# A change to a kernel

A Trainium2 kernel in Tile for eight cores. Each change is traced through the code before it is run; then its result is given, and at the end why.

## The inputs

From the reference program:

~~~python
D_MODEL = 1024
BATCH = 1
SEQ = 256
DEPTH = 2
N_A_LAYERS = max(1, DEPTH // 2)
N_B_LAYERS = DEPTH - N_A_LAYERS
D_RNN = D_MODEL
N_RG_BLOCKS = 8
RG_BW = D_RNN // N_RG_BLOCKS
CONV_WIDTH = 4
RG_C = 8.0
N_HEADS = 8
HEAD_DIM = 128
D_ATTN = N_HEADS * HEAD_DIM
MOBA_BLOCK = 256
MOBA_TOPK = 3
Q_CHUNK = 64
ROPE_THETA = 10000.0
EPS = 1e-6
NEG_INF = -1e30
kernel_name = "hawk_moba_yoco_hybrid"
_drawn_inputs = setup_float32
def setup_float32(seed: int = 0) -> dict:
    key = jax.random.key(0)
    ks = jax.random.split(key, 24)
    f32 = jnp.float32
    nA, nB = N_A_LAYERS, N_B_LAYERS
    def nrm(k, shape, scale):
        return jax.random.normal(k, shape, f32) * scale
    x = jax.random.normal(ks[0], (BATCH, SEQ, D_MODEL), f32)
    a_norm = 1.0 + nrm(ks[1], (nA, D_MODEL), 0.02)
    a_in_w = nrm(ks[2], (nA, D_MODEL, 2 * D_RNN), D_MODEL ** -0.5)
    a_conv_w = nrm(ks[3], (nA, CONV_WIDTH, D_RNN), CONV_WIDTH ** -0.5)
    a_conv_b = nrm(ks[4], (nA, D_RNN), 0.02)
    a_r_w = nrm(ks[5], (nA, N_RG_BLOCKS, RG_BW, RG_BW), RG_BW ** -0.5)
    a_r_b = nrm(ks[6], (nA, D_RNN), 0.02)
    a_i_w = nrm(ks[7], (nA, N_RG_BLOCKS, RG_BW, RG_BW), RG_BW ** -0.5)
    a_i_b = nrm(ks[8], (nA, D_RNN), 0.02)
    a_c = jax.random.uniform(ks[9], (nA, D_RNN), f32, 0.9, 0.999)
    a_base = a_c ** (1.0 / RG_C)
    a_lambda = jnp.log(a_base) - jnp.log1p(-a_base)
    a_out_w = nrm(ks[10], (nA, D_RNN, D_MODEL), D_RNN ** -0.5)
    kv_norm = 1.0 + nrm(ks[11], (D_MODEL,), 0.02)
    kv_w = nrm(ks[12], (D_MODEL, 2 * D_ATTN), D_MODEL ** -0.5)
    k_norm = 1.0 + nrm(ks[13], (HEAD_DIM,), 0.02)
    b_norm = 1.0 + nrm(ks[14], (nB, D_MODEL), 0.02)
    b_in_w = nrm(ks[15], (nB, D_MODEL, 2 * D_ATTN), D_MODEL ** -0.5)
    q_norm = 1.0 + nrm(ks[16], (nB, HEAD_DIM), 0.02)
    b_out_w = nrm(ks[17], (nB, D_ATTN, D_MODEL), D_ATTN ** -0.5)
    return {"x": x, "a_norm": a_norm, "a_in_w": a_in_w, "a_conv_w": a_conv_w, "a_conv_b": a_conv_b,
            "a_r_w": a_r_w, "a_r_b": a_r_b, "a_i_w": a_i_w, "a_i_b": a_i_b, "a_lambda": a_lambda,
            "a_out_w": a_out_w, "kv_norm": kv_norm, "kv_w": kv_w, "k_norm": k_norm,
            "b_norm": b_norm, "b_in_w": b_in_w, "q_norm": q_norm, "b_out_w": b_out_w}
def setup_float32(seed=0):
    import zlib
    import numpy as np
    out = dict(_drawn_inputs(seed))
    spreads = {}
    factors = {'a_norm': 6.02,
     'a_r_b': 8.0,
     'a_i_b': 8.0,
     'kv_norm': 8.0,
     'k_norm': 8.0,
     'b_norm': 8.0,
     'q_norm': 8.0}
    for name, (base, spread) in spreads.items():
        noise = np.random.default_rng([zlib.crc32(name.encode()), seed]).standard_normal(out[name].shape)
        drawn = base * np.exp(spread * noise) if base else spread * noise
        out[name] = __import__('jax').numpy.asarray(drawn.astype(out[name].dtype))
    for name, factor in factors.items():
        out[name] = (out[name] * factor).astype(out[name].dtype)
    return out
def setup_inputs():
    return {k: jnp.asarray(v).astype(jnp.bfloat16) for k, v in setup_float32(0).items()}
~~~

## The kernel

This version passes the check below.

~~~python
import math
import numpy as np
import concourse.bass as bass
from concourse import mybir
BF = mybir.dt.bfloat16
HF = mybir.dt.float16
F32 = mybir.dt.float32
AF = mybir.ActivationFunctionType
ALU = mybir.AluOpType
P = 128
EPS = 1e-6
NEG = -1e30
RG_C = 8.0
SYNC = mybir.DependencyInfo(mybir.DependencyClass.Sync, mybir.DependencyReason.DATA)
def input_shard_spec():
    c = ("core_a", "core_b", "hbm")
    return {
        "a_conv_w": (None, None, c),
        "a_conv_b": (None, c),
        "a_r_w": (None, c, None, None),
        "a_r_b": (None, c),
        "a_i_w": (None, c, None, None),
        "a_i_b": (None, c),
        "a_lambda": (None, c),
        "a_out_w": (None, None, c),
        "b_out_w": (None, None, c),
    }
def rope_table():
    half = 64
    inv = 10000.0 ** (-np.arange(half, dtype=np.float32) / np.float32(half))
    ang = inv[:, None].astype(np.float32) * np.arange(256, dtype=np.float32)[None, :]
    ang = np.concatenate([ang, ang], axis=0)
    return np.stack([np.cos(ang), np.sin(ang)], axis=1).astype(np.float16)
def kernel(tc, ins, outs):
    nc = tc.nc
    tab_d = nc.inline_tensor(rope_table(), name="rope_tab")
    with tc.tile_pool(name="sb", bufs=1) as sb, tc.tile_pool(
        name="ps", bufs=1, space=bass.MemoryType.PSUM
    ) as pp:
        with tc.manual_schedule():
            body(tc, nc, ins, outs[0], tab_d, sb, pp)
def body(tc, nc, ins, out, tab_d, sb, pp):
    def ps(bank, shape, dt=F32):
        return pp.tile(shape, dt, name="ps_" + bank, tag=bank)
    def st(shape, dt, name):
        return sb.tile(shape, dt, name=name)
    V, S, G, PE, SY = nc.vector, nc.scalar, nc.gpsimd, nc.tensor, nc.sync
    x = ins["x"]
    y = [st([P, P], HF, f"y{t}") for t in range(2)]
    yg = [st([P, 8, P], HF, f"yg{t}") for t in range(2)]
    x2b = [st([P, P], HF, f"x2b{t}") for t in range(2)]
    x2g = [st([P, 8, P], HF, f"x2g{t}") for t in range(2)]
    og = [st([P, m], HF, f"og{i}") for i, m in enumerate((P, 64, 64))]
    ogg = [st([P, 8, m], HF, f"ogg{i}") for i, m in enumerate((P, 64, 64))]
    ob = [st([m, P], BF, f"ob{i}") for i, m in enumerate((P, 64, 64))]
    obg = [st([m, 8, P], BF, f"obg{i}") for i, m in enumerate((P, 64, 64))]
    bufs = yg + x2g + ogg + obg
    xt = [st([P, 1024], BF, f"x{t}") for t in range(2)]
    wA = st([P, 2, 8, P], BF, "wA")
    prmA = st([8, P], BF, "prmA")
    prmT = st([4, P], BF, "prmT")
    prmL = st([1, P], BF, "prmL")
    prmB = st([3, P], BF, "prmB")
    prmC = st([18, P], BF, "prmC")
    rw = st([P, 2, P], BF, "rw")
    wAo = st([P, 8, P], BF, "wAo")
    wBo = st([P, 8, P], BF, "wBo")
    W4r = st([P, 4, 8, P], BF, "W4r")
    W4 = st([P, 4, 8, P], HF, "W4")
    tab = st([P, 2, 256], HF, "tab")
    wa_src = ins["a_in_w"][0].rearrange("(k p) n -> p k n", p=P)
    kv_src = ins["kv_w"].rearrange("(k p) n -> p k n", p=P)
    b_src = ins["b_in_w"][0].rearrange("(k p) n -> p k n", p=P)
    ident = st([P, P], BF, "ident")
    mask = st([P, P], BF, "mask")
    rot = st([P, P], BF, "rot")
    idh = st([P, P], HF, "idh")
    ones = st([P, P], BF, "ones")
    onef = st([P, 1], F32, "onef")
    epsb = st([P, 1], F32, "epsb")
    eps2 = st([P, 1], F32, "eps2")
    xbn = st([P, 4 + 256], HF, "xbn")
    wrm = st([P, 512], BF, "wrm")
    G.dma_start(prmA[:], ins["a_norm"][0].rearrange("(k p) -> k p", p=P))
    for h in range(2):
        hs_ = slice(512 * h, 512 * h + 512)
        SY.dma_start(xt[0][:, hs_], x[0, 0:P, hs_])
    SY.dma_start(xt[1][:], x[0, P : 2 * P, :])
    S.preload_act_table_set("natural_log_exp_and_others")
    acol = S.partition_id() * P
    for h in range(2):
        ks = slice(4 * h, 4 * h + 4)
        S.dma_start(wA[:, 0, ks], wa_src[:, ks, bass.ds(acol, P)])
    SY.dma_start(prmT[:], ins["a_conv_w"][0])
    col = SY.partition_id() * P
    SY.dma_start(rw[:, 0], ins["a_r_w"][0, 0])
    SY.dma_start(wA[:, 1, 0:4], wa_src[:, 0:4, bass.ds(col + 1024, P)])
    SY.dma_start(rw[:, 1], ins["a_i_w"][0, 0])
    SY.dma_start(wA[:, 1, 4:8], wa_src[:, 4:8, bass.ds(col + 1024, P)])
    SY.dma_start(W4r[:, 0], kv_src[:, :, bass.ds(col, P)])
    SY.dma_start(prmC[0:8], ins["kv_norm"].rearrange("(k p) -> k p", p=P))
    SY.dma_start(prmC[8:16], ins["b_norm"][0].rearrange("(k p) -> k p", p=P))
    SY.dma_start(prmC[16:17], ins["k_norm"][:].unsqueeze(0))
    SY.dma_start(prmC[17:18], ins["q_norm"][:, :])
    SY.dma_start(tab[:], tab_d[:, :, :])
    SY.dma_start(W4r[:, 1], b_src[:, :, bass.ds(col, P)])
    SY.dma_start(wAo[:], ins["a_out_w"][0].rearrange("(k p) n -> p k n", p=P))
    SY.dma_start(W4r[:, 2], b_src[:, :, bass.ds(col + 1024, P)])
    G.memset(ident[:], 0.0)
    G.affine_select(
        ident[:], ident[:], pattern=[[-1, P]], base=0, channel_multiplier=1,
        compare_op=ALU.not_equal, fill=1.0,
    )
    G.dma_start(prmL[:], ins["a_lambda"][:, :])
    for row, nm in enumerate(("a_conv_b", "a_r_b", "a_i_b")):
        G.dma_start(prmB[row : row + 1], ins[nm][:, :])
    G.memset(mask[:], 0.0)
    G.affine_select(
        mask[:], mask[:], pattern=[[-1, P]], base=0, channel_multiplier=1,
        compare_op=ALU.is_ge, fill=NEG,
    )
    G.memset(rot[:], 0.0)
    G.affine_select(
        rot[:], rot[:], pattern=[[-1, P]], base=-64, channel_multiplier=1,
        compare_op=ALU.not_equal, fill=-1.0,
    )
    G.affine_select(
        rot[:], rot[:], pattern=[[-1, P]], base=64, channel_multiplier=1,
        compare_op=ALU.not_equal, fill=1.0,
    )
    identf = st([P, P], F32, "identf")
    V.memset(ones[:], 1.0)
    V.memset(wrm[:], 0.0)
    V.memset(onef[:], 1.0)
    V.memset(epsb[:], EPS)
    V.memset(eps2[:], EPS * EPS)
    V.memset(xbn[:, 0:4], 0.0)
    V.tensor_copy(idh[:], ident[:])
    V.tensor_copy(identf[:], ident[:])
    wps = ps("h", [P, 512])
    def warm(n, w=512):
        for _ in range(n):
            PE.matmul(wps[:, 0:w], ones[:], wrm[:, 0:w], start=True, stop=True)
    warm(4)
    an = st([P, 8], BF, "an")
    xT = st([P, 8, 2, P], HF, "xT")
    ss = st([P, 3], F32, "ss")
    junk = st([P, 1024], BF, "junk")
    xp = [[ps("bcde"[2 * t + h], [P, 4, P], BF) for h in range(2)] for t in range(2)]
    for k in range(8):
        PE.transpose(xp[0][k // 4][:, k % 4], xt[0][:, k * P : (k + 1) * P], ident[:])
        if k == 3:
            anp = ps("a", [P, 8], BF)
            PE.transpose(anp[:], prmA[:], ident[0:8, 0:8])
    for k in range(8):
        PE.transpose(xp[1][k // 4][:, k % 4], xt[1][:, k * P : (k + 1) * P], ident[:])
    prT = ps("f", [P, 4], BF)
    PE.transpose(prT[:], prmT[:], ident[0:4, 0:4])
    def evac(t, h):
        ks = slice(4 * h, 4 * h + 4)
        V.tensor_tensor(
            xT[:, ks, t], xp[t][h][:], an[:, ks].unsqueeze(2).to_broadcast([P, 4, P]), ALU.mult
        )
    taps = st([P, 4], F32, "taps")
    rwk = st([P, 3, 4, P], HF, "rwk")
    V.tensor_copy(an[:], anp[:])
    evac(0, 0)
    evac(0, 1)
    S.activation(junk[:, 0:512], xt[0][:, 0:512], AF.Square, accum_out=ss[:, 0:1])
    S.activation(junk[:, 512:1024], xt[0][:, 512:1024], AF.Square, accum_out=ss[:, 2:3])
    S.activation(junk[:], xt[1][:], AF.Square, accum_out=ss[:, 1:2])
    evac(1, 0)
    V.tensor_copy(taps[:], prT[:])
    evac(1, 1)
    for k in range(4):
        G.tensor_scalar(rwk[:, 2, k], ident[:], taps[:, k : k + 1], None, ALU.mult)
    ssb = ps("a", [P, 2, P])
    for t, cols in ((0, (0, 2)), (1, (1,))):
        for c in cols:
            PE.matmul(
                ssb[:, t], ss[:, c : c + 1].to_broadcast([P, P]), identf[:],
                start=c == cols[0], stop=c == cols[-1],
            )
    lam_ps = ps("b", [P, 1], BF)
    PE.transpose(lam_ps[:], prmL[:], ident[0:1, 0:1])
    rbc = st([P, 2, P], F32, "rbc")
    S.activation(rbc[:], ssb[:], AF.Ln, scale=1.0 / 1024, bias=epsb[:])
    S.activation(rbc[:], rbc[:], AF.Exp, scale=-0.5)
    xb_ps = ps("g", [P, 2, P])
    for t in range(2):
        for k in range(8):
            PE.matmul(xb_ps[:, t], wA[:, 0, k], xT[:, k, t], start=k == 0, stop=k == 7)
    prB = ps("f", [P, 3], BF)
    PE.transpose(prB[:], prmB[:], ident[0:3, 0:3])
    for k in range(2):
        V.tensor_scalar(rwk[:, 0, k], rw[:, 0], taps[:, k : k + 1], None, ALU.mult)
    lam = st([P, 1], F32, "lam")
    lr = st([P, 1], F32, "lr")
    sp4 = st([P, 1], F32, "sp4")
    sm4 = st([P, 1], F32, "sm4")
    V.tensor_scalar(lr[:], lam_ps[:], -RG_C / 2, 0.0, ALU.mult, ALU.max)
    V.scalar_tensor_tensor(lam[:], lr[:], 4 / RG_C, lam_ps[:], ALU.mult, ALU.add)
    S.activation(lam[:], lam[:], AF.Exp, scale=-1.0)
    S.activation(lam[:], lam[:], AF.Ln, bias=1.0)
    S.preload_act_table_set("exp_and_others")
    V.tensor_tensor(
        xbn[:, 4:260].rearrange("p (t f) -> p t f", t=2), xb_ps[:], rbc[:], ALU.mult
    )
    for k in range(2, 4):
        V.tensor_scalar(rwk[:, 0, k], rw[:, 0], taps[:, k : k + 1], None, ALU.mult)
    prh = st([P, 1], BF, "prh")
    rib = st([P, 3], F32, "rib")
    V.tensor_copy(prh[:], prB[:, 0:1])
    V.tensor_copy(rib[:], prB[:])
    V.scalar_tensor_tensor(sp4[:], lam[:], RG_C / 2, lr[:], ALU.mult, ALU.add)
    V.tensor_scalar(sm4[:], sp4[:], -1.0, None, ALU.mult)
    g_ps = ps("d", [P, 2, P])
    ri_ps = ps("b", [P, 256])
    ii_ps = ps("c", [P, 256])
    cv_ps = ps("e", [P, 256])
    gb_ps = ps("a", [P, 2])
    for k in range(4):
        PE.matmul(g_ps[:], wA[:, 1, k], xT[:, k], start=k == 0, stop=False)
    for k in range(4):
        PE.matmul(ri_ps[:], rwk[:, 0, k], xbn[:, 1 + k : 257 + k], start=k == 0, stop=k == 3)
    for g in range(2):
        PE.matmul(gb_ps[:, g : g + 1], rw[:, g], prh[:], start=True, stop=True)
    gb = st([P, 2], F32, "gb")
    V.tensor_tensor(gb[:], gb_ps[:], rib[:, 1:3], ALU.add)
    V.tensor_scalar(gb[:], gb[:], 0.5, None, ALU.mult)
    for k in range(4):
        V.tensor_scalar(rwk[:, 1, k], rw[:, 1], taps[:, k : k + 1], None, ALU.mult)
    for k in range(4):
        PE.matmul(ii_ps[:], rwk[:, 1, k], xbn[:, 1 + k : 257 + k], start=k == 0, stop=k == 3)
    for k in range(4, 8):
        PE.matmul(g_ps[:], wA[:, 1, k], xT[:, k], start=False, stop=k == 7)
    for k in range(4):
        PE.matmul(cv_ps[:], rwk[:, 2, k], xbn[:, 1 + k : 257 + k], start=k == 0, stop=k == 3)
    prC = ps("f", [P, 18], BF)
    PE.transpose(prC[:], prmC[:], ident[0:18, 0:18])
    with tc.collective(
        replica_groups=[list(range(8))], shared_outs=[b[:] for b in bufs], sems=10
    ) as cc:
        def gather(i, dst, src):
            inc = cc.remote_dma_broadcast_einops(
                dst[:], src[:], remote_sem=cc.sems[i], repeat="R p f -> S p R f"
            )
            cc.wait_inc(cc.sems[i], inc, acquire=[dst[:]])
        gn = st([P, 2, P], F32, "gn")
        tr = st([P, 256], F32, "tr")
        a = st([P, 256], F32, "a")
        tl = st([P, 256], F32, "tl")
        w = st([P, 256], F32, "w")
        ti = st([P, 256], F32, "ti")
        tg = st([P, 2, P], F32, "tg")
        bt = st([P, 256], F32, "bt")
        hs = st([P, 256], F32, "hs")
        S.activation(tr[:], ri_ps[:], AF.Tanh, bias=gb[:, 0:1], scale=0.5)
        S.activation(a[:], tr[:], AF.Exp, bias=sm4[:], scale=sm4[:])
        S.activation(tl[:], tr[:], AF.Tanh, bias=sp4[:], scale=sp4[:])
        S.activation(ti[:], ii_ps[:], AF.Tanh, bias=gb[:, 1:2], scale=0.5)
        V.tensor_tensor(gn[:], g_ps[:], rbc[:], ALU.mult)
        S.activation(tg[:], gn[:], AF.Tanh, scale=0.5)
        S.preload_act_table_set("sqrt_and_others")
        V.tensor_tensor(w[:], a[:], a[:], ALU.mult)
        V.scalar_tensor_tensor(w[:], w[:], 1.0, tl[:], ALU.add, ALU.mult)
        for t in range(2):
            tt = slice(t * P, (t + 1) * P)
            S.activation(w[:, tt], w[:, tt], AF.Sqrt, scale=1.0 / 16)
        S.preload_act_table_set("natural_log_exp_and_others")
        V.tensor_scalar(bt[:], cv_ps[:], rib[:, 0:1], None, ALU.add)
        V.scalar_tensor_tensor(bt[:], ti[:], 1.0, bt[:], ALU.add, ALU.mult)
        V.scalar_tensor_tensor(gn[:], tg[:], 1.0, gn[:], ALU.add, ALU.mult)
        prc = st([P, 18], F32, "prc")
        V.tensor_copy(prc[:], prC[:])
        V.tensor_scalar(prc[:, 17:18], prc[:, 17:18], 1.0 / math.sqrt(P), None, ALU.mult)
        def foldv(z, k, c0):
            V.tensor_scalar(W4[:, z, k], W4r[:, z, k], prc[:, c0 + k : c0 + k + 1], None, ALU.mult)
        def foldg(z, k, c0):
            G.tensor_scalar(W4[:, z, k], W4r[:, z, k], prc[:, c0 + k : c0 + k + 1], None, ALU.mult)
        def folds(z, k, c0):
            S.activation(W4[:, z, k], W4r[:, z, k], AF.Copy, scale=prc[:, c0 + k : c0 + k + 1])
        for k in range(4):
            foldg(0, k, 0)
        warm(8)
        pcol = PE.partition_id() * P
        x2p = [ps("eg"[t], [P, P]) for t in range(2)]
        for t in range(2):
            PE.matmul(x2p[t][:], xt[t][:, bass.ds(pcol, P)], ident[:], start=True, stop=False)
        warm(8)
        for t in range(2):
            tt = slice(t * P, (t + 1) * P)
            V.tensor_tensor(bt[:, tt], bt[:, tt], w[:, tt], ALU.mult)
            V.tensor_tensor_scan(
                hs[:, tt], a[:, tt], bt[:, tt],
                0.0 if t == 0 else hs[:, t * P - 1 : t * P], ALU.mult, ALU.add,
            )
            yi = V.tensor_tensor(y[t][:], hs[:, tt], gn[:, t], ALU.mult)
            gather(t, yg[t], y[t])
        d = SY.dma_start(W4r[:, 3, 0:4], kv_src[:, 0:4, bass.ds(col + 1024, P)])
        tc.add_manual_dep(d.ins, yi.ins.name, SYNC, reason="send first")
        CG = st([P, 2, 256], F32, "CG")
        SG = st([P, 2, 256], F32, "SG")
        for z in range(2):
            for T, c in ((CG, 0), (SG, 1)):
                S.activation(T[:, z], tab[:, c], AF.Copy, scale=prc[:, 16 + z : 17 + z])
        for k in range(4, 8):
            foldv(0, k, 0)
        for k in range(8):
            foldv(1, k, 8)
        for k in range(3):
            foldg(2, k, 8)
        for k in range(3, 8):
            foldv(2, k, 8)
        for t in range(2):
            for k in range(8):
                PE.matmul(x2p[t][:], wAo[:, k], yg[t][:, k], start=False, stop=k == 7)
            if t == 0:
                warm(2)
            xi = S.copy(x2b[t][:], x2p[t][:])
            gather(2 + t, x2g[t], x2b[t])
        d = SY.dma_start(W4r[:, 3, 4:8], kv_src[:, 4:8, bass.ds(col + 1024, P)])
        tc.add_manual_dep(d.ins, xi.ins.name, SYNC, reason="send first")
        SY.dma_start(wBo[:], ins["b_out_w"][0].rearrange("(k p) n -> p k n", p=P))
        def pair(shape, dt, nm):
            return [st(shape, dt, f"{nm}{t}") for t in range(2)]
        sq = pair([P, 8, P], HF, "sq")
        usq = pair([P, 2, P], BF, "usq")
        t1 = pair([P, 2, P], HF, "t1")
        t2 = pair([P, 2, P], HF, "t2")
        mes = pair([P, P], BF, "mes")
        rr = pair([P, 2, P], F32, "rr")
        rxb = pair([P, P], F32, "rxb")
        kqn = pair([P, 2, P], HF, "kqn")
        ve = pair([P, P], HF, "ve")
        gx = pair([P, P], F32, "gx")
        ge = pair([P, P], F32, "ge")
        gs = pair([P, P], F32, "gs")
        mx = pair([P, 1], F32, "mx")
        den = pair([P, 1], F32, "den")
        rd = pair([P, 1], F32, "rd")
        rx = pair([P, 1], F32, "rx")
        pr = pair([P, 2, P], HF, "pr")
        dp = pair([P, P], HF, "dp")
        pT = pair([P, 2, P], HF, "pT")
        kq = [[None, None], [None, None]]
        ms, un, rp, gp, vp, sc, pp_, op = ([None, None] for _ in range(8))
        def mm_kq(t, z):
            kq[t][z] = ps(('ba', 'ce')[t][z], [P, P])
            for k in range(8):
                PE.matmul(kq[t][z][:], W4[:, z, k], x2g[t][:, k], start=k == 0, stop=k == 7)
        def do_sq(t):
            V.tensor_tensor(sq[t][:], x2g[t][:], x2g[t][:], ALU.mult)
        def mm_ms(t):
            ms[t] = ps('gb'[t], [P, P])
            for k in range(8):
                PE.matmul(ms[t][:], ones[:], sq[t][:, k], start=k == 0, stop=k == 7)
        def do_mes(t, E):
            if E is S:
                S.activation(mes[t][:], ms[t][:], AF.Identity, scale=EPS / 1024, bias=eps2[:])
            else:
                V.tensor_scalar(mes[t][:], ms[t][:], EPS / 1024, EPS * EPS, ALU.mult, ALU.add)
        def do_usq(t, z):
            S.activation(usq[t][:, z], kq[t][z][:], AF.Square)
        def do_t(t, z, dst, T):
            V.tensor_tensor(dst[t][:, z], kq[t][z][:], T[:, z, t * P : (t + 1) * P], ALU.mult)
        def mm_una(t):
            un[t] = ps('hg'[t], [P, 2, P])
            PE.matmul(un[t][:], ones[:], usq[t][:], start=True, stop=False)
        def mm_unb(t):
            PE.matmul(un[t][:], ones[:], mes[t][:].unsqueeze(1).to_broadcast([P, 2, P]), start=False, stop=True)
        def do_rrl(t):
            S.activation(rr[t][:], un[t][:], AF.Ln, scale=1.0 / P)
        def do_rre(t):
            S.activation(rr[t][:], rr[t][:], AF.Exp, scale=-0.5)
        def do_rxl(t):
            S.activation(rxb[t][:], ms[t][:], AF.Ln, scale=1.0 / 1024, bias=epsb[:])
        def do_rxe(t):
            S.activation(rxb[t][:], rxb[t][:], AF.Exp, scale=-0.5)
        def mm_rpa(t):
            rp[t] = ps('hh'[t], [P, 2, P])
            PE.matmul(rp[t][:], ident[:], t1[t][:], start=True, stop=False)
        def mm_rpb(t):
            PE.matmul(rp[t][:], rot[:], t2[t][:], start=False, stop=True)
        def do_kqn(t):
            V.tensor_tensor(kqn[t][:], rp[t][:], rr[t][:], ALU.mult)
        def mm_rxm(t):
            vp[t] = ps('gh'[t], [P, 2, P])
            PE.matmul(vp[t][:, 1, 0:1], rxb[t][0:1, :], onef[0:1, :], start=True, stop=True)
        def do_rxc(t):
            V.tensor_copy(rx[t][:], vp[t][:, 1, 0:1])
        def mm_g(t):
            gp[t] = ps('ea'[t], [P, P])
            for k in range(8):
                PE.matmul(gp[t][:], W4[:, 2, k], x2g[t][:, k], start=k == 0, stop=k == 7)
        def mm_v(t):
            for k in range(8):
                PE.matmul(vp[t][:, 0], x2g[t][:, k], W4[:, 3, k], start=k == 0, stop=k == 7)
        def mm_mk(t):
            sc[t] = ps('bc'[t], [P, 2, P])
            PE.matmul(sc[t][:, t], ident[:], mask[:], start=True, stop=False)
        def mm_sc(t):
            PE.matmul(sc[t][:, t], kqn[t][:, 1], kqn[t][:, 0], start=False, stop=True)
            if t:
                PE.matmul(sc[t][:, 0], kqn[t][:, 1], kqn[0][:, 0], start=True, stop=True)
        def do_mx(t):
            V.reduce_max(
                mx[t][:], sc[t][:, 0 : t + 1].rearrange("p j f -> p (j f)"),
                axis=mybir.AxisListType.X, negate=True,
            )
        def do_p(t):
            S.activation(
                pr[t][:, 0 : t + 1], sc[t][:, 0 : t + 1], AF.Exp, bias=mx[t][:], accum_out=den[t][:]
            )
        def do_rd(t):
            V.reciprocal(rd[t][:], den[t][:])
        def do_dp(t):
            V.tensor_scalar(dp[t][:], idh[:], rd[t][:], None, ALU.mult)
        def mm_pT(t):
            pp_[t] = ps('ba'[t], [P, 2, P])
            for j in range(t + 1):
                PE.matmul(pp_[t][:, j], pr[t][:, j], dp[t][:], start=True, stop=True)
        def do_pTc(t, E):
            if E is S:
                S.copy(pT[t][:, 0 : t + 1], pp_[t][:, 0 : t + 1])
            else:
                V.tensor_copy(pT[t][:, 0 : t + 1], pp_[t][:, 0 : t + 1])
        def do_gx(t):
            V.tensor_tensor(gx[t][:], gp[t][:], rxb[t][:], ALU.mult)
        def do_gc(t):
            V.tensor_scalar(ge[t][:], gx[t][:], -80.0, None, ALU.max)
        def do_ge1(t):
            S.activation(ge[t][:], ge[t][:], AF.Exp, scale=-1.0)
        def do_ge2(t):
            S.activation(ge[t][:], ge[t][:], AF.Ln, bias=1.0)
        def do_ge3(t):
            S.activation(ge[t][:], ge[t][:], AF.Exp, scale=-1.0)
        def do_gs(t):
            V.tensor_tensor(gs[t][:], gx[t][:], ge[t][:], ALU.mult)
        def do_ve(t, E):
            if E is S:
                S.activation(ve[t][:], vp[t][:, 0], AF.Copy, scale=rx[t][:])
            else:
                V.tensor_scalar(ve[t][:], vp[t][:, 0], rx[t][:], None, ALU.mult)
        def mm_pv(t):
            op[t] = ps('ah'[t], [P, P])
            for j in range(t + 1):
                PE.matmul(op[t][:], ve[j][:], pT[t][:, j], start=j == 0, stop=j == t)
        def do_og(t):
            if t == 0:
                V.tensor_tensor(og[0][:], op[0][:], gs[0][:], ALU.mult)
                gather(4, ogg[0], og[0])
                return
            for i in range(2):
                h = slice(64 * i, 64 * i + 64)
                V.tensor_tensor(og[1 + i][:], op[1][:, h], gs[1][:, h], ALU.mult)
                gather(5 + i, ogg[1 + i], og[1 + i])
        def warm2(n):
            wp2 = ps('d', [P, 512])
            for _ in range(n):
                PE.matmul(wp2[:], ones[:], wrm[:], start=True, stop=True)
        mm_kq(0, 0)
        do_sq(0)
        foldg(3, 3, 0)
        mm_kq(0, 1)
        foldg(3, 2, 0)
        foldv(3, 0, 0)
        do_usq(0, 0)
        foldv(3, 1, 0)
        do_sq(1)
        mm_ms(0)
        do_usq(0, 1)
        mm_una(0)
        do_t(0, 1, t1, CG)
        mm_kq(1, 1)
        do_mes(0, S)
        do_t(0, 0, t1, CG)
        do_t(0, 1, t2, SG)
        do_rxl(0)
        mm_unb(0)
        do_t(0, 0, t2, SG)
        mm_kq(1, 0)
        foldg(3, 6, 0)
        foldv(3, 7, 0)
        do_rrl(0)
        foldv(3, 4, 0)
        foldv(3, 5, 0)
        do_usq(1, 1)
        mm_ms(1)
        do_rre(0)
        do_t(1, 1, t1, CG)
        do_usq(1, 0)
        do_t(1, 1, t2, SG)
        mm_rpa(0)
        mm_una(1)
        do_t(1, 0, t1, CG)
        do_mes(1, S)
        mm_rpb(0)
        do_t(1, 0, t2, SG)
        do_rxe(0)
        mm_unb(1)
        do_kqn(0)
        do_rxl(1)
        mm_g(0)
        do_rrl(1)
        mm_mk(0)
        mm_sc(0)
        do_rre(1)
        mm_rpa(1)
        do_gx(0)
        mm_rpb(1)
        do_mx(0)
        do_rxe(1)
        mm_rxm(0)
        mm_mk(1)
        do_kqn(1)
        mm_g(1)
        do_p(0)
        do_gc(0)
        do_rxc(0)
        mm_sc(1)
        do_ge1(0)
        do_rd(0)
        mm_v(0)
        do_dp(0)
        do_gx(1)
        do_ge2(0)
        do_mx(1)
        mm_pT(0)
        do_ge3(0)
        mm_rxm(1)
        do_ve(0, V)
        do_pTc(0, S)
        do_gs(0)
        do_p(1)
        mm_pv(0)
        do_gc(1)
        do_rxc(1)
        do_og(0)
        do_ge1(1)
        mm_v(1)
        do_rd(1)
        do_dp(1)
        do_ge2(1)
        mm_pT(1)
        warm2(2)
        do_ge3(1)
        do_ve(1, V)
        do_pTc(1, S)
        do_gs(1)
        mm_pv(1)
        do_og(1)
        fp = [ps('feg'[i], [P, P]) for i in range(3)]
        spans = ((0, 0, P), (1, 0, 64), (1, 64, P))
        for i, (t, lo, hi) in enumerate(spans):
            PE.matmul(fp[i][0 : hi - lo], x2b[t][:, lo:hi], idh[:], start=True, stop=False)
        for i, (t, lo, hi) in enumerate(spans):
            m = hi - lo
            for k in range(8):
                PE.matmul(fp[i][0:m], ogg[i][:, k], wBo[:, k], start=False, stop=k == 7)
            oi = S.copy(ob[i][:], fp[i][0:m])
            gather(7 + i, obg[i], ob[i])
        for i, (t, lo, hi) in enumerate(spans):
            d = SY.dma_start(
                out[0, t * P + lo : t * P + hi, :], obg[i][:].rearrange("p k n -> p (k n)")
            )
            if i == 0:
                tc.add_manual_dep(d.ins, oi.ins.name, SYNC, reason="send first")
~~~

## The check

Each version is built for the chip and then run in the instruction-level simulator with its race detector on. The run must end, and the outputs must be finite and agree with the reference within bounds. A version can fail by a data race, a semaphore race, a deadlock, NaN or inf, wrong values, a read of memory that it has not written, or a refusal by the build. The simulator fills memory that was never written with NaN and refuses most reads of bytes that still belong to an earlier tile. Tile gives a tile its slot at its first write; tiles of one tag take their slots in the order in which the code first writes them, while other ready work may be reordered; a deadlock over slots is found when the kernel is built.

## Change 1, to the kernel above

~~~diff
--- before.py
+++ after.py
@@ -152,10 +152,11 @@
         if k == 3:
             anp = ps("a", [P, 8], BF)
             PE.transpose(anp[:], prmA[:], ident[0:8, 0:8])
-    for k in range(8):
-        PE.transpose(xp[1][k // 4][:, k % 4], xt[1][:, k * P : (k + 1) * P], ident[:])
-    prT = ps("f", [P, 4], BF)
-    PE.transpose(prT[:], prmT[:], ident[0:4, 0:4])
+    ssb = ps("g", [P, 2, P])
+    def bsum(t, c, start, stop):
+        PE.matmul(
+            ssb[:, t], ss[:, c : c + 1].to_broadcast([P, P]), identf[:], start=start, stop=stop
+        )
     def evac(t, h):
         ks = slice(4 * h, 4 * h + 4)
         V.tensor_tensor(
@@ -163,77 +164,88 @@
         )
     taps = st([P, 4], F32, "taps")
     rwk = st([P, 3, 4, P], HF, "rwk")
-    V.tensor_copy(an[:], anp[:])
-    evac(0, 0)
-    evac(0, 1)
-    S.activation(junk[:, 0:512], xt[0][:, 0:512], AF.Square, accum_out=ss[:, 0:1])
-    S.activation(junk[:, 512:1024], xt[0][:, 512:1024], AF.Square, accum_out=ss[:, 2:3])
-    S.activation(junk[:], xt[1][:], AF.Square, accum_out=ss[:, 1:2])
-    evac(1, 0)
-    V.tensor_copy(taps[:], prT[:])
-    evac(1, 1)
-    for k in range(4):
-        G.tensor_scalar(rwk[:, 2, k], ident[:], taps[:, k : k + 1], None, ALU.mult)
-    ssb = ps("a", [P, 2, P])
-    for t, cols in ((0, (0, 2)), (1, (1,))):
-        for c in cols:
-            PE.matmul(
-                ssb[:, t], ss[:, c : c + 1].to_broadcast([P, P]), identf[:],
-                start=c == cols[0], stop=c == cols[-1],
-            )
-    lam_ps = ps("b", [P, 1], BF)
-    PE.transpose(lam_ps[:], prmL[:], ident[0:1, 0:1])
-    rbc = st([P, 2, P], F32, "rbc")
-    S.activation(rbc[:], ssb[:], AF.Ln, scale=1.0 / 1024, bias=epsb[:])
-    S.activation(rbc[:], rbc[:], AF.Exp, scale=-0.5)
-    xb_ps = ps("g", [P, 2, P])
-    for t in range(2):
-        for k in range(8):
-            PE.matmul(xb_ps[:, t], wA[:, 0, k], xT[:, k, t], start=k == 0, stop=k == 7)
-    prB = ps("f", [P, 3], BF)
-    PE.transpose(prB[:], prmB[:], ident[0:3, 0:3])
-    for k in range(2):
-        V.tensor_scalar(rwk[:, 0, k], rw[:, 0], taps[:, k : k + 1], None, ALU.mult)
+    prh = st([P, 1], BF, "prh")
+    rib = st([P, 3], F32, "rib")
+    gb = st([P, 2], F32, "gb")
     lam = st([P, 1], F32, "lam")
     lr = st([P, 1], F32, "lr")
     sp4 = st([P, 1], F32, "sp4")
     sm4 = st([P, 1], F32, "sm4")
-    V.tensor_scalar(lr[:], lam_ps[:], -RG_C / 2, 0.0, ALU.mult, ALU.max)
-    V.scalar_tensor_tensor(lam[:], lr[:], 4 / RG_C, lam_ps[:], ALU.mult, ALU.add)
+    rbc = st([P, 2, P], F32, "rbc")
+    def fold_r(g, k, E):
+        if E is S:
+            S.activation(rwk[:, g, k], rw[:, g], AF.Copy, scale=taps[:, k : k + 1])
+        else:
+            src = ident if g == 2 else rw[:, g]
+            E.tensor_scalar(rwk[:, g, k], src[:], taps[:, k : k + 1], None, ALU.mult)
+    V.tensor_copy(an[:], anp[:])
+    evac(0, 0)
+    S.activation(junk[:, 0:512], xt[0][:, 0:512], AF.Square, accum_out=ss[:, 0:1])
+    bsum(0, 0, True, False)
+    for k in range(8):
+        PE.transpose(xp[1][k // 4][:, k % 4], xt[1][:, k * P : (k + 1) * P], ident[:])
+    prT = ps("f", [P, 4], BF)
+    PE.transpose(prT[:], prmT[:], ident[0:4, 0:4])
+    S.activation(junk[:, 512:1024], xt[0][:, 512:1024], AF.Square, accum_out=ss[:, 2:3])
+    bsum(0, 2, False, True)
+    S.activation(junk[:], xt[1][:], AF.Square, accum_out=ss[:, 1:2])
+    evac(0, 1)
+    evac(1, 0)
+    S.copy(taps[:], prT[:])
+    evac(1, 1)
+    for k in range(2):
+        fold_r(2, k, G)
+    bsum(1, 1, True, True)
+    lam_ps = ps("c", [P, 1], BF)
+    PE.transpose(lam_ps[:], prmL[:], ident[0:1, 0:1])
+    S.activation(lam[:], lam_ps[:], AF.Abs)
+    S.activation(rbc[:], ssb[:], AF.Ln, scale=1.0 / 1024, bias=epsb[:])
     S.activation(lam[:], lam[:], AF.Exp, scale=-1.0)
+    S.activation(rbc[:], rbc[:], AF.Exp, scale=-0.5)
     S.activation(lam[:], lam[:], AF.Ln, bias=1.0)
     S.preload_act_table_set("exp_and_others")
+    xb_ps = ps("a", [P, 2, P])
+    for k in range(8):
+        PE.matmul(xb_ps[:, 0], wA[:, 0, k], xT[:, k, 0], start=k == 0, stop=k == 7)
+    prB = ps("f", [P, 3], BF)
+    PE.transpose(prB[:], prmB[:], ident[0:3, 0:3])
+    for k in range(8):
+        PE.matmul(xb_ps[:, 1], wA[:, 0, k], xT[:, k, 1], start=k == 0, stop=k == 7)
+    for k in range(2):
+        fold_r(0, k, V)
+    V.tensor_copy(prh[:], prB[:, 0:1])
+    V.tensor_copy(rib[:], prB[:])
     V.tensor_tensor(
         xbn[:, 4:260].rearrange("p (t f) -> p t f", t=2), xb_ps[:], rbc[:], ALU.mult
     )
     for k in range(2, 4):
-        V.tensor_scalar(rwk[:, 0, k], rw[:, 0], taps[:, k : k + 1], None, ALU.mult)
-    prh = st([P, 1], BF, "prh")
-    rib = st([P, 3], F32, "rib")
-    V.tensor_copy(prh[:], prB[:, 0:1])
-    V.tensor_copy(rib[:], prB[:])
-    V.scalar_tensor_tensor(sp4[:], lam[:], RG_C / 2, lr[:], ALU.mult, ALU.add)
-    V.tensor_scalar(sm4[:], sp4[:], -1.0, None, ALU.mult)
+        fold_r(0, k, V)
+    for k in range(2, 4):
+        fold_r(1, k, G)
+    for k in range(2, 4):
+        fold_r(2, k, G)
     g_ps = ps("d", [P, 2, P])
     ri_ps = ps("b", [P, 256])
     ii_ps = ps("c", [P, 256])
     cv_ps = ps("e", [P, 256])
-    gb_ps = ps("a", [P, 2])
+    gb_ps = ps("g", [P, 2])
+    for g in range(2):
+        PE.matmul(gb_ps[:, g : g + 1], rw[:, g], prh[:], start=True, stop=True)
     for k in range(4):
         PE.matmul(g_ps[:], wA[:, 1, k], xT[:, k], start=k == 0, stop=False)
     for k in range(4):
         PE.matmul(ri_ps[:], rwk[:, 0, k], xbn[:, 1 + k : 257 + k], start=k == 0, stop=k == 3)
-    for g in range(2):
-        PE.matmul(gb_ps[:, g : g + 1], rw[:, g], prh[:], start=True, stop=True)
-    gb = st([P, 2], F32, "gb")
     V.tensor_tensor(gb[:], gb_ps[:], rib[:, 1:3], ALU.add)
+    V.tensor_scalar(lr[:], lam_ps[:], -RG_C / 2, 0.0, ALU.mult, ALU.max)
+    fold_r(1, 0, V)
     V.tensor_scalar(gb[:], gb[:], 0.5, None, ALU.mult)
-    for k in range(4):
-        V.tensor_scalar(rwk[:, 1, k], rw[:, 1], taps[:, k : k + 1], None, ALU.mult)
+    V.scalar_tensor_tensor(sp4[:], lam[:], RG_C / 2, lr[:], ALU.mult, ALU.add)
+    fold_r(1, 1, V)
+    V.tensor_scalar(sm4[:], sp4[:], -1.0, None, ALU.mult)
+    for k in range(4, 8):
+        PE.matmul(g_ps[:], wA[:, 1, k], xT[:, k], start=False, stop=k == 7)
     for k in range(4):
         PE.matmul(ii_ps[:], rwk[:, 1, k], xbn[:, 1 + k : 257 + k], start=k == 0, stop=k == 3)
-    for k in range(4, 8):
-        PE.matmul(g_ps[:], wA[:, 1, k], xT[:, k], start=False, stop=k == 7)
     for k in range(4):
         PE.matmul(cv_ps[:], rwk[:, 2, k], xbn[:, 1 + k : 257 + k], start=k == 0, stop=k == 3)
     prC = ps("f", [P, 18], BF)
@@ -255,32 +267,34 @@
         tg = st([P, 2, P], F32, "tg")
         bt = st([P, 256], F32, "bt")
         hs = st([P, 256], F32, "hs")
+        u = st([P, 256], F32, "u")
+        prc = st([P, 18], F32, "prc")
         S.activation(tr[:], ri_ps[:], AF.Tanh, bias=gb[:, 0:1], scale=0.5)
         S.activation(a[:], tr[:], AF.Exp, bias=sm4[:], scale=sm4[:])
-        S.activation(tl[:], tr[:], AF.Tanh, bias=sp4[:], scale=sp4[:])
+        V.tensor_scalar(u[:], tr[:], 1.0, sp4[:], ALU.add, ALU.mult)
+        S.activation(tl[:], u[:], AF.Tanh)
+        V.tensor_tensor(gn[:], g_ps[:], rbc[:], ALU.mult)
         S.activation(ti[:], ii_ps[:], AF.Tanh, bias=gb[:, 1:2], scale=0.5)
-        V.tensor_tensor(gn[:], g_ps[:], rbc[:], ALU.mult)
         S.activation(tg[:], gn[:], AF.Tanh, scale=0.5)
         S.preload_act_table_set("sqrt_and_others")
         V.tensor_tensor(w[:], a[:], a[:], ALU.mult)
+        V.tensor_scalar(bt[:], cv_ps[:], rib[:, 0:1], None, ALU.add)
         V.scalar_tensor_tensor(w[:], w[:], 1.0, tl[:], ALU.add, ALU.mult)
+        V.tensor_copy(prc[:], prC[:])
+        V.scalar_tensor_tensor(bt[:], ti[:], 1.0, bt[:], ALU.add, ALU.mult)
+        V.tensor_scalar(prc[:, 17:18], prc[:, 17:18], 1.0 / math.sqrt(P), None, ALU.mult)
+        V.scalar_tensor_tensor(gn[:], tg[:], 1.0, gn[:], ALU.add, ALU.mult)
         for t in range(2):
             tt = slice(t * P, (t + 1) * P)
             S.activation(w[:, tt], w[:, tt], AF.Sqrt, scale=1.0 / 16)
         S.preload_act_table_set("natural_log_exp_and_others")
-        V.tensor_scalar(bt[:], cv_ps[:], rib[:, 0:1], None, ALU.add)
-        V.scalar_tensor_tensor(bt[:], ti[:], 1.0, bt[:], ALU.add, ALU.mult)
-        V.scalar_tensor_tensor(gn[:], tg[:], 1.0, gn[:], ALU.add, ALU.mult)
-        prc = st([P, 18], F32, "prc")
-        V.tensor_copy(prc[:], prC[:])
-        V.tensor_scalar(prc[:, 17:18], prc[:, 17:18], 1.0 / math.sqrt(P), None, ALU.mult)
         def foldv(z, k, c0):
             V.tensor_scalar(W4[:, z, k], W4r[:, z, k], prc[:, c0 + k : c0 + k + 1], None, ALU.mult)
         def foldg(z, k, c0):
             G.tensor_scalar(W4[:, z, k], W4r[:, z, k], prc[:, c0 + k : c0 + k + 1], None, ALU.mult)
         def folds(z, k, c0):
             S.activation(W4[:, z, k], W4r[:, z, k], AF.Copy, scale=prc[:, c0 + k : c0 + k + 1])
-        for k in range(4):
+        for k in range(8):
             foldg(0, k, 0)
         warm(8)
         pcol = PE.partition_id() * P
@@ -304,8 +318,6 @@
         for z in range(2):
             for T, c in ((CG, 0), (SG, 1)):
                 S.activation(T[:, z], tab[:, c], AF.Copy, scale=prc[:, 16 + z : 17 + z])
-        for k in range(4, 8):
-            foldv(0, k, 0)
         for k in range(8):
             foldv(1, k, 8)
         for k in range(3):
~~~

### Trace

**1. The hunks, in order.**
- Hunk 1: the `xp[1]` transposes and `prT` move down. `ssb` goes from bank a to bank g and is written by `bsum`.
- Hunk 2, first part: tile declarations move up, `fold_r` is added, `taps` is evacuated by `S.copy`, `lam_ps` moves b to c, and an `AF.Abs` replaces a V operation for |lambda|.
- Hunk 2, second part: `xb_ps` moves g to a, `gb_ps` moves a to g, the `rwk` folds are split between V and G, and the PE order changes.
- Hunk 3: new `u` [P,256] F32. `tl` is computed from `u`, V work is reordered, `prc` is declared earlier, and `foldg(0,k,0)` covers k 0..7.
- Hunk 4: `foldv(0,4..7)` is removed.

**2. `ssb` and the accumulate bits in bank g.** The writes are `bsum(0, 0, True, False)`, `bsum(0, 2, False, True)` and `bsum(1, 1, True, True)`. The PSUM page of the Trainium skill says a start matmul clears the bits of the whole bank on the quadrants it writes. Could the third call break the first group? Columns 0..127 get ss column 0 with start, then ss column 2 added while the bits stand. Between those two, PE issues transposes into d, e and f only. The third call clears the bits after group 0 has finished; its data stays. PE matmuls complete in program order. Row t=0 is ss0+ss2 and t=1 is ss1, the same sums as before.

**3. Operands of `bsum`.** Each call reads one column of `ss`, written by the Square whose `accum_out` names that column and which stands above it in the code. `identf` is copied by V before any of them. No unwritten column is read.

**4. Does PE waiting early on S form a cycle?** PE now stands at `bsum(0, 0, ...)` until the first Square has run. That Square needs only `xt[0][:, 0:512]`, a DMA on SY. S then runs Square 2 and Square 1, which need `xt` only, then `S.copy(taps[:], prT[:])`, which needs the `prT` transpose. On PE, `prT` follows `bsum(0,0)` and the `xp[1]` transposes, and precedes `bsum(0,2)`. None of these waits on `taps`. If `ss` were tracked as a whole tile, the second Square would wait for `bsum(0,0)`, which waits only for the first. No cycle.

**5. Slots per bank, bufs=1.**
- a: `anp`, `xb_ps`, then kq[0][1]. `xb_ps` waits for `V.tensor_copy(an[:], anp[:])`, the first V operation of this part.
- b: xp[0][0], `ri_ps`, kq[0][0].
- c: xp[0][1], `lam_ps`, `ii_ps`. `lam_ps` waits for `evac(0, 1)`, which needs `an` and transposes already issued.
- d: xp[1][0], `g_ps`. e: xp[1][1], `cv_ps`, x2p[0].
- f: `prT`, `prB`, `prC`. `prB` waits for the S copy to `taps`.
- g: `ssb`, `gb_ps`, x2p[1]. `gb_ps` waits for the Ln into `rbc`.

The code's first writes agree with those orders.

**6. The long life of `lam_ps` in c.** It is read by S Abs, then late by `V.tensor_scalar(lr[:], lam_ps[:], ...)`; `ii_ps` takes the slot after that. Can V reach `lr` without `ii_ps`? Before it on V stands the `gb` add, which needs the two `gb_ps` matmuls. Those need `prh` (V, earlier), `rw` and the freed `ssb`. On PE they come before `g_ps`, `ri_ps` and `ii_ps`. V also passes the `xbn` product, needing `xb_ps` (earlier on PE) and `rbc`. So V gets to `lr` with nothing owed by `ii_ps`. No deadlock.

**7. Do S and V collide on bank c?** S Abs and V `lr` both read it. V `lr` follows the `gb` add, which follows the `gb_ps` matmuls, which follow the Ln on `ssb`. That Ln stands behind Abs on S, a strict FIFO engine. The reads are ordered through this chain of waits.

**8. Other PSUM groups.** In `xb_ps`, half 0 finishes k=7 before half 1's start clears the bits; nothing accumulates on half 0 afterward. The `prB` transpose between them is in bank f. `gb_ps` columns are single matmuls with start and stop. `g_ps` in d starts at k=0 and ends at k=7 with no other start in d.

**9. Are all `rwk` entries written?** Tap-set 0: k=0,1 and k=2,3, all V. Tap-set 1: k=2,3 on G, k=0 and k=1 on V. Tap-set 2: k=0,1 then 2,3 on G. All twelve precede their matmuls in the code. G reads `rw`, `ident` and `taps`, all SBUF, so the ban on GpSimd touching PSUM is kept. In `fold_r`, `src[:]` for a slice `rw[:, g]` takes the whole [P,P] view again; both forms have matching shape.

**10. The |lambda| rewrite.** Previously `lam` was 0.5·max(−4λ,0)+λ: λ for λ>0, and −2λ+λ=−λ otherwise. So it was |λ|, which Abs gives. Then exp(−|λ|), ln(1+·), and `sp4` = 4·that + max(−4λ,0), unchanged. Is Abs in the active set? The ScalarE page of the Trainium skill lists abs among the cheap functions present in every set. Reading bf16 PSUM and writing fp32 SBUF is allowed on ScalarE. `sp4` on V reads `lam` after the S Ln.

**11. `u` and `tl`.** tanh(sp4·tr+sp4) becomes tanh((tr+1)·sp4), the same value. One scalar is an immediate and one is [P,1] fp32; the scalar-operands page of the Trainium skill speaks of an immediate beside another scalar of any dtype, so the mix is no obstacle. Order: S runs `tr`, `a`, `tl`; V runs `u` after `tr`, then `gn`. `ti` needs `ii_ps`, whose last V fold stands before `u`. Closed without a cycle.

**12. The rest of hunk 3.** V `w`=a·a needs `a`; `bt` needs `cv_ps`; the second `w` needs `tl`; `prc` needs `prC`, a PE transpose of earlier DMA data; `bt` needs `ti`; `gn` in place follows `tg` reading it. The Sqrts on S wait for `w` only, and between the sqrt preload and the next preload S runs nothing else. `prc[:,17:18]` is scaled before its readers, the CG/SG activations.

**13. Folds of W4 slot 0.** `for k in range(8): foldg(0, k, 0)` writes every k, so deleting `foldv(0,4..7)` leaves no gap for `mm_kq(0, 0)`. G needs `W4r[:,0]` and `prc`, neither of which depends on a gather, so later work on G is only delayed. The gathers' semaphores, counts and manual dependencies are untouched.

**14. Space.** The only new tile is `u`, 1 KiB per partition; PSUM tags stay at eight banks.

**15. Weighing.** The riskiest new access is the late V read of `lam_ps` in bank c ahead of `ii_ps`. It closes with the two `gb_ps` matmuls standing before `ii_ps` on PE and the Ln releasing `ssb` behind Abs on S. Arithmetic is equivalent and every new read has a writer ahead of it. The forecast is that this version passes.

Verdict before the run: it passes the check (chance of passing: 92 in 100).

### Result

The version passed the check.

## Why change 1 passed

A near version deadlocked:

~~~text
concourse.bass_interp.DeadlockException: Deadlock detected!
Tile ps_h_257 (needed by I-258, InstMatmult from kernel.py::200) is waiting for a slot of tag 'h' of pool 'ps' (bufs=1); all of that tag's slots are held by ps_h_199.
If the tiles on a line above must be live at the same time, raise bufs= for their tag or give some of them another tag.
Core 0, ins I-259, InstActivation from kernel.py::201 deadlocked waiting for instruction I-258, InstMatmult from kernel.py::200 to complete in instruction I-259
Core 0, ins I-260, InstActivation from kernel.py::202 deadlocked waiting for instruction I-259, InstActivation from kernel.py::201 to start in instruction I-260
[cut]
~~~

From that version to this one:

~~~diff
--- before.py
+++ after.py
@@ -197,5 +197,5 @@
         fold_r(2, k, G)
     bsum(1, 1, True, True)
-    lam_ps = ps("h", [P, 1], BF)
+    lam_ps = ps("c", [P, 1], BF)
     PE.transpose(lam_ps[:], prmL[:], ident[0:1, 0:1])
     S.activation(lam[:], lam_ps[:], AF.Abs)
~~~

The place that broke in the near version was the slot for `lam_ps`. The rule is given under "The check" and by the message: with `bufs=1`, a tile gets its tag's slot at its first write, and only once the earlier tile there is released.

In the near version `lam_ps` had tag "h", which `wps` holds. `wps` is written by `warm(4)` early, but also by both `warm(8)` calls and `warm(2)` inside the collective. Those matmuls stand after the `lam_ps` transpose on PE, so `ps_h_199`, which is `wps`, the only earlier tile of tag "h", could not be freed. By the line numbers of the hunk, I-258 (line 200) is the transpose and waited for it; I-259 (line 201, the Abs) waited for I-258, and I-260 (line 202, the Ln) for I-259.

`lam_ps = ps("c", [P, 1], BF)` prevents this. Bank c was held by `xp[0][1]`, whose last reader is `evac(0, 1)`. On V that follows the opening memsets and copies, `an` and `evac(0, 0)`, and its transposes come earlier on PE, so nothing behind the `lam_ps` transpose is needed.

The next c tile, `ii_ps`, waits for V's `lr` read. The `gb` add ahead of that read needs the two `gb_ps` matmuls, issued before `ii_ps`; the other V work ahead needs no `ii_ps` result. Hardware: not run.

The trace in hindsight. The forecast was right. Step 5 decided the entry to bank c: "`lam_ps` waits for `evac(0, 1)`, which needs `an` and transposes already issued". Step 6 decided the exit, with the `gb_ps` matmuls ahead of `ii_ps`. Step 5 lists banks a to g and leaves out h, where `wps` stays live until `warm(2)`; that was the near version's fault, and this version puts no other tile there in that span. Step 7 leans on strict FIFO for ScalarE. The pass settles in the simulator the early `bsum` wait of step 4 and the bank c order.

To carry over. When a PSUM tile is moved to another tag with `bufs=1`, find the last use of the tag's current holder, including helpers such as `warm` called much later, and check that no such use stands behind the new tile's first write on the same engine.
